# A change to a kernel

A Trainium2 kernel in raw Bass. Each change is traced through the code before it is run; then its result is given, and at the end why.

## The inputs

From the reference program:

~~~python
D_MODEL = 1024
BATCH = 1
SEQ = 512
DEPTH = 1
DEC_BATCH = 8
DEC_SEQ = 4
PAST_LEN = 512
PAGE_SIZE = 128
ATTN_W = D_MODEL // 2
POOL_W = D_MODEL - ATTN_W
HEAD_DIM = 64
QK_HEAD = 2 * HEAD_DIM
VAL_DIM = 2 * HEAD_DIM
N_HEADS = ATTN_W // VAL_DIM
QK_W = N_HEADS * QK_HEAD
POOL_WINDOWS = (2, 4, 8, 16)
N_POOL_GROUPS = len(POOL_WINDOWS)
POOL_GROUP_W = POOL_W // N_POOL_GROUPS
POOL_BUF = max(POOL_WINDOWS) - 1
IN_W = POOL_W + 2 * QK_W + N_HEADS * VAL_DIM
MIX_W = POOL_W + N_HEADS * VAL_DIM
N_EXPERTS = 32
TOP_K = 4
D_FF = D_MODEL
SWIGLU_LIMIT = 7.0
SWIGLU_ALPHA = 1.702
EXPERT_BLOCK = 128
Q_BLOCK = 128
RMS_EPS = 1e-6
NEG_INF = -1e30
kernel_name = 'hymba_pool_diffattn_moe_step'
_drawn_inputs = setup_inputs
def setup_inputs(seed: int = 0) -> dict:
    key = jax.random.key(seed)
    ks = jax.random.split(key, 26)
    f32 = jnp.float32
    n_pages = PAST_LEN // PAGE_SIZE
    n_used = DEC_BATCH * n_pages
    n_phys = n_used + max(1, n_used // 4)
    def nrm(k, shape, s):
        return jax.random.normal(k, shape, f32) * s
    page_table = jax.random.permutation(ks[5], n_phys)[:n_used].reshape(DEC_BATCH, n_pages).astype(jnp.int32)
    return {
        'x_prompt': nrm(ks[0], (BATCH, SEQ, D_MODEL), 1.0),
        'x_sample': nrm(ks[1], (DEC_BATCH, DEC_SEQ, D_MODEL), 1.0),
        'state_pool': nrm(ks[2], (DEPTH, DEC_BATCH, POOL_BUF, POOL_W), 1.0),
        'cache_k': nrm(ks[3], (DEPTH, n_phys, PAGE_SIZE, N_HEADS, QK_HEAD), 1.0),
        'cache_v': nrm(ks[4], (DEPTH, n_phys, PAGE_SIZE, N_HEADS, VAL_DIM), 1.0),
        'page_table': page_table,
        'norm1_g': 1.0 + nrm(ks[6], (DEPTH, D_MODEL), 0.02),
        'w_in': nrm(ks[7], (DEPTH, D_MODEL, IN_W), D_MODEL ** -0.5),
        'pool_w': nrm(ks[8], (DEPTH, N_POOL_GROUPS, POOL_GROUP_W, POOL_GROUP_W), POOL_GROUP_W ** -0.5),
        'pool_scale': 1.0 + nrm(ks[9], (DEPTH, POOL_W), 0.1),
        'lambda_q1': nrm(ks[10], (DEPTH, HEAD_DIM), 0.1),
        'lambda_k1': nrm(ks[11], (DEPTH, HEAD_DIM), 0.1),
        'lambda_q2': nrm(ks[12], (DEPTH, HEAD_DIM), 0.1),
        'lambda_k2': nrm(ks[13], (DEPTH, HEAD_DIM), 0.1),
        'subln_g': 1.0 + nrm(ks[14], (DEPTH, VAL_DIM), 0.02),
        'w_out': nrm(ks[15], (DEPTH, MIX_W, D_MODEL), MIX_W ** -0.5),
        'norm2_g': 1.0 + nrm(ks[16], (DEPTH, D_MODEL), 0.02),
        'router_w': nrm(ks[17], (DEPTH, D_MODEL, N_EXPERTS), D_MODEL ** -0.5),
        'router_b': nrm(ks[18], (DEPTH, N_EXPERTS), 0.01),
        'w1': nrm(ks[19], (DEPTH, N_EXPERTS, D_MODEL, 2 * D_FF), D_MODEL ** -0.5),
        'b1': nrm(ks[20], (DEPTH, N_EXPERTS, 2 * D_FF), 0.01),
        'w2': nrm(ks[21], (DEPTH, N_EXPERTS, D_FF, D_MODEL), D_FF ** -0.5),
        'b2': nrm(ks[22], (DEPTH, N_EXPERTS, D_MODEL), 0.01),
        'normf_g': 1.0 + nrm(ks[23], (D_MODEL,), 0.02),
    }
def setup_inputs(seed=0):
    import zlib
    import numpy as np
    out = dict(_drawn_inputs(seed))
    spreads = {}
    factors = {'lambda_q1': 3.948, 'b1': 8.0, 'b2': 8.0, 'normf_g': 2.903}
    for name, (base, spread) in spreads.items():
        noise = np.random.default_rng([zlib.crc32(name.encode()), seed]).standard_normal(out[name].shape)
        drawn = base * np.exp(spread * noise) if base else spread * noise
        out[name] = jnp.asarray(drawn.astype(out[name].dtype))
    for name, factor in factors.items():
        out[name] = (out[name] * factor).astype(out[name].dtype)
    return out
~~~

## The kernel

This version passes the check below. Parts that the changes do not touch are left out, as marked.

~~~python
from contextlib import ExitStack
import numpy as np
import concourse.bass as bass
from concourse import mybir
ALU = mybir.AluOpType
ACT = mybir.ActivationFunctionType
F32 = mybir.dt.float32
F32R = mybir.dt.float32r
I32 = mybir.dt.int32
U32 = mybir.dt.uint32
AX = mybir.AxisListType.X
P = 128
D = 1024
SEQ = 512
NB = 8
NS = 4
NTOK = SEQ + NB * NS
TILES = [(0, 128), (128, 128), (256, 128), (384, 128), (512, 32)]
NT = len(TILES)
H = 4
HD = 64
# ... lines 22 to 27 left out
KT = D // P
# ... lines 29 to 33 left out
SLOPES = [2.0 ** (-8.0 * (h + 1) / H) for h in range(H)]
MASKED = 1e34
RAW, RING = 4, 4
CH = 2048
# ... lines 38 to 40 left out
TABLE = NE + 3
SPARE = NE + 2
UNUSED = 65536.0
A_V, A_QT, A_KT, A_DIST = 0, 2560, 4736, 6912
# ... lines 45 to 51 stand in the diff
A_RT, A_TRI, A_CUM = 5376, 5888, 10240
A_LAM, A_GSUB = 12864, 13120
ARENA = 13312
SLOT_H = (0, 1, 3, 4, 2)
# ... lines 56 to 110 left out
def build(nc, a):
# ... lines 112 to 117 left out
    with ExitStack() as ctx:
        def sb(name, shape, dt=F32):
            return ctx.enter_context(nc.sbuf_tensor(name, shape, dt))
        def sem(name):
            return ctx.enter_context(nc.semaphore(name))
        raw = sb("raw", [P, RAW, CH])
# ... lines 124 to 132 left out
        st = sb("stats", [P, 64])
# ... lines 134 to 149 left out
        ps = ctx.enter_context(nc.psum_tensor("ps", [P, 8, 512], F32))
        def A(at, *shape):
            n = int(np.prod(shape))
            v = ar[:, at:at + n]
            if len(shape) == 2:
                v = v.rearrange("p (a b) -> p a b", a=shape[0])
            if len(shape) == 3:
                v = v.rearrange("p (a b c) -> p a b c", a=shape[0], b=shape[1])
            return v
        ident = cst[:, C_ID:C_ID + P]
        lamv, gsub = A(A_LAM, 4 * HD), A(A_GSUB, P)
        slots = A(6784, P)
        rbias, lgt, sel, oh4, kv4 = A(A_RT, NE), A(A_RT + 32, NE), A(A_RT + 64, NT, NE), A(A_RT + 224, 4, NE), A(A_RT + 352, 4, NE)
        before = A(A_CUM, NT + 1, NE)
        tri, ones = A(A_TRI, P), A(A_TRI + P, P)
        iota = cst[:, C_IOTA:C_IOTA + 640]
        v_nat, q_t, k_t = A(A_V, NT, 512), A(A_QT, H, NTOK), A(A_KT, H, NTOK)
        dist, dist_s = A(A_DIST, 512), A(A_DIST + 512, 576)
        k_nat, u_smp = A(A_KN, NT, 512), A(A_US, 512)
        u_nat = raw[:, 3, :].rearrange("p (t n) -> p t n", t=4)
        band = A(A_BAND, 4, 3, P)
        sband = A(A_BAND + 1536, 4, 2, 32)
        x_buf = raw[:, 1, :].rearrange("p (a n) -> p a n", a=2)
        xn, g1 = [raw[:, 2, 0:D], A(A_XN, D)], raw[:, 2, D:2 * D]
# ... lines 174 to 184 stand in the diff
        g2, h2_t, rw = A(A_G2, D), A(A_H2T, 2, D), A(A_RW, KT, NE)
        h2 = raw[:, 3, :].rearrange("p (a n) -> p a n", a=2)
        sq1, sq2 = A(A_SQ1, D), A(A_SQ2, D)
# ... lines 188 to 193 stand in the diff
            return src.rearrange("p h (b x) -> p h b x", x=32)[:, :, :, 0:NS]
        x_hi, x_lo = t_hi[:, :, 0:P], t_lo[:, :, 0:P]
        act_hi, act_lo = t_hi[:, :, P:2 * P], t_lo[:, :, P:2 * P]
        neglam = st[:, 0:1]
        s_x = [sem(f"x_loaded{i}") for i in range(2)]
        s_cst = sem("constants_loaded")
        s_g1 = sem("g1_loaded")
        s_late = sem("pool_inputs_loaded")
        s_raw = [sem(f"raw_loaded{i}") for i in range(RAW)]
        s_hi, s_lo = sem("hi_done"), sem("lo_done")
        s_pad, s_ss, s_rt, s_xn, s_tp = sem("pads_zeroed"), sem("squares_summed"), sem("root_done"), sem("xn_done"), sem("xn_transposed")
        s_th, s_tl = sem("xt_hi_done"), sem("xt_lo_done")
        s_dve, s_act_c, s_pool_c = sem("dve_chain"), sem("act_chain"), sem("pool_chain")
        s_bh, s_lam, s_lame = sem("bias_rounded"), sem("lambda_dots"), sem("lambda_exps")
        s_z, s_ze = sem("z_unit_done"), sem("z_unit_out")
        s_kt, s_kte = sem("k_transposed"), sem("kt_out")
        s_d, s_de, s_po, s_ph, s_pl = sem("pool_diff"), sem("pool_diff_out"), sem("pool_lin"), sem("pool_hi"), sem("pool_lo")
        s_sc, s_sb, s_mx, s_e = sem("scores_done"), sem("scores_biased"), sem("max_done"), sem("exp_done")
        s_a, s_atr, s_ate, s_pv = sem("weights_done"), sem("weights_transposed"), sem("weights_t_out"), sem("pv_done")
        s_os, s_or, s_on, s_ot, s_oh_, s_ol = (sem(n) for n in ("o_squares", "o_root", "o_normed", "o_transposed", "o_hi", "o_lo"))
        s_pg = [sem(f"pages_loaded{i}") for i in range(3)]
        s_qb, s_kp, s_kc, s_sss = sem("q_blocks"), sem("pages_used"), sem("page_t_out"), sem("sample_scores")
        s_smx, s_se, s_sa, s_ptr, s_pe = (sem(n) for n in ("sample_max", "sample_exp", "sample_weights", "sample_wt", "sample_wt_out"))
# ... lines 217 to 222 stand in the diff
        s_bs = sem("bias_selector")
        s_pc = sem("chunk_multiplied")
        s_g, s_s, s_l, s_t, s_ac = sem("glu_clamped"), sem("sigmoid_done"), sem("lin_clamped"), sem("gated"), sem("act_done")
        s_at, s_ah, s_al = sem("act_transposed"), sem("act_hi_done"), sem("act_lo_done")
        s_ye, s_sca = sem("y_out"), sem("rows_scattered")
# ... lines 228 to 234 stand in the diff
            return PRO + W1C + PER * (m - 1)
        def second(m):
            return PRO + W1C + PER * m + W1C
        EXTRA = PRO + PER * NE
        assert EXTRA % RAW == 0 and EXTRA % RING == 0 and PRO % RAW == 0
        def slot_count(g, off):
            return g * 2, off
        class Chunks:
# ... lines 243 to 246 left out
            def slot(self, j):
                return (self.base + j) % RING
# ... lines 249 to 266 left out
        def _(sp):
# ... lines 268 to 273 left out
            def load_pro(g):
# ... lines 275 to 277 left out
                sp.dma_start(raw[:, 0, :].rearrange("p (k n) -> p k n", k=KT), src).then_inc(s_raw[0], 16)
            load_x(0)
            sp.dma_start(g1, a["norm1_g"].to_broadcast([P, D])).then_inc(s_g1, 16)
# ... lines 281 to 287 left out
            for half in range(2):
                rows = slice(NE * half, NE * half + NE)
                sp.dma_start(ar[rows, 0:2 * D], a["b1"][0]).then_inc(s_cst, 16)
                sp.dma_start(ar[rows, 2 * D:3 * D], a["b2"][0]).then_inc(s_cst, 16)
            for i, n in enumerate(("lambda_q1", "lambda_k1", "lambda_q2", "lambda_k2")):
                sp.dma_start(lamv[:, i * HD:(i + 1) * HD], a[n].to_broadcast([P, HD])).then_inc(s_cst, 16)
# ... lines 294 to 300 left out
            sp.wait_ge(s_xn, NT)
# ... lines 302 to 307 left out
            def load_pages(cache, b, s):
                if s == 0:
                    sp.wait_ge(s_lo, PRO)
                if s == 1:
                    sp.wait_ge(s_po, 4)
                if s >= 3:
                    sp.wait_ge(s_kp, H * (s - 2))
# ... lines 315 to 321 left out
            def load_expert(ck, j, e, k, second_half):
                if second_half:
                    src = a["w2"][0][bass.ds(e, 1), 256 * k:256 * k + 256, :].rearrange("a (k p) n -> p (a k) n", p=P)
                    dst = raw[:, ck.raw_slot(j), :].rearrange("p (k n) -> p k n", k=2)
                else:
                    src = a["w1"][0][bass.ds(e, 1), P * k:P * k + P, :].rearrange("a p n -> (a p) n")
                    dst = raw[:, ck.raw_slot(j), :]
                return sp.dma_start(dst, src).then_inc(s_raw[ck.raw_slot(j)], 16)
            start = Chunks(PRO, 0)
            for j in range(W1C):
                if j == 0:
                    sp.wait_ge(s_kp, 2 * NB * H)
                if j == 3:
                    sp.wait_ge(s_h2t, NT)
                    sp.wait_ge(s_h2d, 16 * NT)
# ... lines 337 to 366 left out
            sp.dma_start(raw[:, 3, 0:D], a["normf_g"].rearrange("(a n) -> a n", a=1).to_broadcast([P, D])).then_inc(s_gf, 16)
            y_rows = y_dram.rearrange("(t k) d -> t (k d)", k=TOPK)
            for t, (r, n) in enumerate(TILES):
                sp.dma_start(choices[t][0:n, :], y_rows[r:r + n, :]).then_inc(s_fy[t], 16)
            y_out = [(a["y_prompt"].rearrange("b t d -> (b t) d"), 128 * t) for t in range(4)] + [(a["y_sample"].rearrange("b t d -> (b t) d"), 0)]
# ... lines 372 to 378 stand in the diff
        def _(pool):
            pool.memset(t_hi[:, :, NTOK:640].bitcast(F32), 0.0)
            pool.memset(t_lo[:, :, NTOK:640].bitcast(F32), 0.0)
# ... lines 382 to 385 left out
            pool.dma_start(a["new_pool_prompt"][0, 0], u_nat[P - BUF:P, 3, :]).then_inc(s_ust, 16)
            pool.dma_start(a["new_pool_sample"][0, :, BUF - NS:BUF, :], u_smp[0:32, :]).then_inc(s_ust, 16)
            pool.dma_start(a["new_pool_sample"][0, :, 0:BUF - NS, :], a["state_pool"][0, :, NS:BUF, :]).then_inc(s_outp, 16)
            def store(nat, prompt, sample):
                pool.dma_start(a[prompt][0, 0].rearrange("(t p) h d -> p t (h d)", p=P), nat[:, 0:4, :]).then_inc(s_outp, 16)
                pool.dma_start(a[sample][0].rearrange("b t h d -> (b t) (h d)"), nat[0:32, 4, :]).then_inc(s_outp, 16)
            pool.wait_ge(s_ze, LAST_UNIT[5])
# ... lines 393 to 404 stand in the diff
                pool.dma_start(h_res[0:n, SLOT_H[t], :], src[r:r + n, :]).then_inc(signal, 16)
            reload_x(0, s_xr[0])
            reload_x(1, s_xr[0])
            pool.wait_ge(s_qb, 2)
            pool.wait_ge(s_sss, NB * H)
            reload_x(2, s_xr[1])
            reload_x(3, s_xr[1])
            pool.dma_start(g2, a["norm2_g"].to_broadcast([P, D])).then_inc(s_late2, 16)
# ... lines 413 to 415 left out
            pool.wait_ge(s_kp, 2 * NB * H)
            reload_x(4, s_xr[2])
            for t, (r, n) in enumerate(TILES):
# ... lines 419 to 422 left out
            pool.wait_ge(s_lge, NT)
            pool.wait_ge(s_tab, 3)
            pool.wait_ge(s_h2d, 16 * NT)
            def alone():
                pool.sem_inc(s_carry, 1)
            def make_onehot(m, column, rows, chain):
# ... lines 429 to 435 left out
                for t in range(NT):
                    last = pool.tensor_scalar(onehot[:, t, :], rows, rank_c[:, t:t + 1], None, ALU.is_equal)
                last.then_inc(s_ohd, 1)
# ... lines 439 to 450 left out
            def gated(m, half):
# ... lines 452 to 456 left out
                pool.tensor_tensor(tmp[:, cols], glu[:, cols], sig[:, cols], ALU.mult).then_inc(s_t, 1)
# ... lines 458 to 460 left out
                pool.tensor_tensor(act[:, cols], tmp[:, cols], lin[:, cols], ALU.mult).then_inc(s_ac, 1)
# ... lines 462 to 492 left out
            def further(e, r, i):
# ... lines 494 to 499 left out
                for half in range(2):
                    gated(i + NE, half)
                scatter(i + NE, SPARE, chain + 3)
# ... lines 503 to 508 stand in the diff
                n = TILES[t][1]
                act_e.wait_ge(s_gm, t + 1)
                act_e.activation(gate[0:n, t, :], top[0:n, 0:4], ACT.Exp, bias=st[0:n, 44:45], accum_out=st[0:n, 45:46]).then_inc(s_ge, 1)
            def split_hi(slot_raw, slot, loaded):
                act_e.wait_ge(s_raw[slot_raw], loaded)
                act_e.activation(hi[:, slot, :], raw[:, slot_raw, :], ACT.Copy).then_inc(s_hi, 1)
            def pro_hi(g):
                if g >= RING:
                    act_e.wait_ge(s_z, LAST_UNIT[g - RING])
                split_hi(0, g % RING, 16 * (g + 1))
            def norm1_sums(t):
                n = TILES[t][1]
                act_e.wait_ge(s_x[t % 2], 16 * (t // 2 + 1))
                act_e.activation(sq1[0:n, :], x_buf[0:n, t % 2, :], ACT.Square, accum_out=st[0:n, 2 + t:3 + t]).then_inc(s_ss, 1)
                act_e.wait_ge(s_ss, t + 1)
                act_e.activation(st[0:n, 8 + t:9 + t], st[0:n, 2 + t:3 + t], ACT.Sqrt, scale=1.0 / D, bias=eps[0:n]).then_inc(s_rt, 1)
            act_e.wait_ge(s_g1, 32)
            norm1_sums(0)
            for t, (_, n) in enumerate(TILES):
                if t + 1 < NT:
                    norm1_sums(t + 1)
                act_e.wait_ge(s_tp, t + 1)
                if t == 0:
                    act_e.wait_ge(s_pad, 1)
                src = ps[:, 2 * (t % 2):2 * (t % 2) + 2, :].rearrange("p b (k c) -> p (b k) c", c=P)[:, :, 0:n]
# ... lines 534 to 542 stand in the diff
            for i, (c, kind, t, part) in enumerate(UNITS):
# ... lines 544 to 550 stand in the diff
                    h = 2 * (c - 2) + t
                    n = NTOK // 2
                    act_e.activation(q_t[:, h, n * part:n * part + n], ps[:, bank, 0:n], ACT.Copy, scale=HD ** -0.5).then_inc(s_ze, 1)
                else:
                    n = TILES[t][1]
                    col = 256 * (c % 2)
                    dst = {"u": u_nat, "k": k_nat, "v": v_nat}[kind]
                    dst = u_smp[0:n, col:col + 256] if kind == "u" and t == 4 else dst[0:n, t, col:col + 256]
                    act_e.activation(dst, ps[0:n, bank, 0:256], ACT.Copy).then_inc(s_ze, 1)
                if i + 1 in LAST_UNIT:
                    pro_hi(LAST_UNIT.index(i + 1) + RING)
            def pool_diff(g):
                act_e.wait_ge(s_d, g + 1)
                if g >= 2:
                    act_e.wait_ge(s_po, g - 1)
                act_e.activation(d_t[g % 2][:, 0:512], ps[:, 2 * (g % 2), :], ACT.Copy)
                act_e.activation(d_t[g % 2][:, 512:544], ps[:, 2 * (g % 2) + 1, 0:32], ACT.Copy).then_inc(s_de, 1)
            def pool_hi(g):
                act_e.wait_ge(s_po, g + 1)
                b = 4 + 2 * (g % 2)
                act_e.activation(t_hi[:, g, 0:512], ps[:, b, :], ACT.Copy, scale=psc[:, g:g + 1])
                act_e.activation(t_hi[:, g, 512:544], ps[:, b + 1, 0:32], ACT.Copy, scale=psc[:, g:g + 1]).then_inc(s_ph, 1)
# ... lines 573 to 578 left out
            def o_root(i, n):
                act_e.wait_ge(s_os, i + 1)
                act_e.activation(st[0:n, 28:32], st[0:n, 28:32], ACT.Sqrt, scale=1.0 / P, bias=eps[0:n]).then_inc(s_or, 1)
            def o_hi(i):
                act_e.wait_ge(s_ot, i + 1)
                src = ps[:, 7, :].rearrange("p (h c) -> p h c", c=P)
                if i < 4:
                    act_e.activation(t_hi[:, 4:8, P * i:P * i + P], src, ACT.Copy).then_inc(s_oh_, 1)
                else:
                    act_e.activation(sample_cols(t_hi, i - 4), every_32(src), ACT.Copy).then_inc(s_oh_, 1)
            def weights_t(i):
# ... lines 590 to 593 left out
                act_e.activation(at_sb[:, i % 2, 0:nk], ps[:, 4 + i % 2, 0:nk], ACT.Copy).then_inc(s_ate, 1)
            for i in range(17):
                if i < 16:
                    nk = P * (i // 4 + 1)
                    act_e.wait_ge(s_mx, i + 1)
                    for c in range(2):
                        w = pr[:, 2 * (i % 2) + c, 0:nk]
                        e = act_e.activation(w, w, ACT.Exp, bias=st[:, 20 + 2 * (i % 2) + c:21 + 2 * (i % 2) + c],
                                             accum_out=st[:, 24 + 2 * (i % 2) + c:25 + 2 * (i % 2) + c])
                    e.then_inc(s_e, 1)
                if i >= 1:
                    weights_t(i - 1)
                    if i >= 6 and i % 4 == 2:
# ... lines 607 to 622 stand in the diff
            start = Chunks(PRO, 0)
            def norm2_sums(t):
                n = TILES[t][1]
                act_e.wait_ge(s_he, 4 * t + 4)
                act_e.activation(sq2[0:n, :], h_res[0:n, SLOT_H[t], :], ACT.Square, accum_out=st[0:n, 36 + t:37 + t]).then_inc(s_n2, 1)
                act_e.wait_ge(s_n2, t + 1)
                act_e.activation(st[0:n, 36 + t:37 + t], st[0:n, 36 + t:37 + t], ACT.Sqrt, scale=1.0 / D, bias=eps[0:n]).then_inc(s_r2, 1)
            def h2_out(t):
                n = TILES[t][1]
# ... lines 632 to 635 left out
                act_e.activation(h2_t[:, t % 2, :].rearrange("p (k c) -> p k c", c=P)[:, :, 0:n], src, ACT.Copy).then_inc(s_h2e, 1)
# ... lines 637 to 655 left out
            def expert_hi(ck, j):
                act_e.wait_ge(s_pc, ck.number(j) - PRO - RING + 1)
                split_hi(ck.raw_slot(j), ck.slot(j), ck.loaded(j))
            def rows_hi(m, src_sem, done, dst):
                act_e.wait_ge(src_sem, m + 1)
                src = ps[:, 6:8, :].rearrange("p b (k c) -> p (b k) c", c=P)
                act_e.activation(dst, src, ACT.Copy).then_inc(done, 1)
            def selector(dst, e):
                return act_e.activation(dst[:], cst[0:2 * NE, bass.ds(C_EYE + e, 1)].to_broadcast([2 * NE, P]), ACT.Copy)
            def sigmoid(m, half):
# ... lines 666 to 669 left out
                act_e.activation(sig[:, cols], glu[:, cols], ACT.Sigmoid, scale=ALPHA).then_inc(s_s, 1)
            def y_out(m, done):
# ... lines 672 to 674 left out
                act_e.activation(y_sb, ps[:, 4:6, :].rearrange("p b n -> p (b n)"), ACT.Copy).then_inc(s_ye, 1)
# ... lines 676 to 716 left out
            def further(e, r, i):
# ... lines 718 to 725 left out
                rows_hi(i + NE, s_at, s_ah, act_hi)
                for j in range(W1C, PER):
                    expert_hi(ck, j)
                y_out(i + NE, ck.number(PER) - PRO)
# ... lines 730 to 740 stand in the diff
            def link(ins):
                chain[0] += 1
                ins.then_inc(s_dve, 1)
                v.wait_ge(s_dve, chain[0])
            def split_lo(slot_raw, slot, hi_done):
                v.wait_ge(s_hi, hi_done)
                v.tensor_tensor(lo[:, slot, :], raw[:, slot_raw, :], hi[:, slot, :].bitcast(F32), ALU.subtract).then_inc(s_lo, 1)
            def pro_lo(g):
                split_lo(0, g % RING, g + 1)
            def norm1_rows(t):
                n = TILES[t][1]
                v.wait_ge(s_rt, t + 1)
                link(v.reciprocal(st[0:n, 2 + t:3 + t], st[0:n, 8 + t:9 + t]))
                if t >= 2:
                    v.wait_ge(s_tp, t - 1)
                v.scalar_tensor_tensor(out=xn[t % 2][0:n, :], in0=x_buf[0:n, t % 2, :], scalar=st[0:n, 2 + t:3 + t], in1=g1[0:n, :],
                                       op0=ALU.mult, op1=ALU.mult).then_inc(s_xn, 1)
            v.wait_ge(s_g1, 32)
            norm1_rows(0)
            for t, (_, n) in enumerate(TILES):
                if t + 1 < NT:
# ... lines 762 to 765 left out
                if t in (0, 3):
                    pro_lo(t // 3)
            pro_lo(2)
            pro_lo(3)
            v.wait_ge(s_cst, 16 * 13)
            v.wait_ge(s_bh, 1)
            v.scalar_tensor_tensor(out=bias_r[:], in0=bias_r[:].bitcast(F32), scalar=cst[0:2 * NE, C_NEGM:C_NEGM + 1],
                                   in1=ar[0:2 * NE, 0:3 * D], op0=ALU.mult, op1=ALU.add).then_inc(s_bh, 1)
# ... lines 774 to 779 stand in the diff
            link(v.tensor_scalar(st[:, 18:19], cst[:, C_M1:C_M1 + 1], neglam, cst[:, C_M0:C_M0 + 1], ALU.mult, ALU.add))
            link(v.tensor_scalar(gsub, gsub, 1.0 - LAMBDA_INIT, None, ALU.mult))
            def k_out(hp):
                v.wait_ge(s_kt, hp + 1)
                for hh in range(2):
# ... lines 785 to 791 stand in the diff
            k_out(1)
            pro_lo(11)
            for g in range(4):
                v.wait_ge(s_ph, g + 1)
                b = 4 + 2 * (g % 2)
                v.scalar_tensor_tensor(out=t_lo[:, g, 0:512], in0=ps[:, b, :], scalar=psc[:, g:g + 1],
                                       in1=t_hi[:, g, 0:512].bitcast(F32), op0=ALU.mult, op1=ALU.subtract)
                v.scalar_tensor_tensor(out=t_lo[:, g, 512:544], in0=ps[:, b + 1, 0:32], scalar=psc[:, g:g + 1],
                                       in1=t_hi[:, g, 512:544].bitcast(F32), op0=ALU.mult, op1=ALU.subtract).then_inc(s_pl, 1)
            def o_norm(i, n):
# ... lines 802 to 807 left out
                v.tensor_reduce(st[0:n, 28:32], o_sq[0:n].rearrange("p (h c) -> p h c", c=P), AX, ALU.add).then_inc(s_os, 1)
# ... lines 809 to 811 left out
                v.tensor_tensor(ov, ov, gsub[0:n].unsqueeze(1).to_broadcast([n, 4, P]), ALU.mult).then_inc(s_on, 1)
            def o_lo(i):
                v.wait_ge(s_oh_, i + 1)
                src = ps[:, 7, :].rearrange("p (h c) -> p h c", c=P)
                if i < 4:
                    v.tensor_tensor(t_lo[:, 4:8, P * i:P * i + P], src, t_hi[:, 4:8, P * i:P * i + P].bitcast(F32), ALU.subtract).then_inc(s_ol, 1)
                else:
                    v.tensor_tensor(sample_cols(t_lo, i - 4), every_32(src), sample_cols(t_hi, i - 4).bitcast(F32), ALU.subtract).then_inc(s_ol, 1)
            def bias_max(i):
# ... lines 821 to 824 left out
                for c in range(2):
                    e = v.scalar_tensor_tensor(out=pr[:, p2 + c, 0:nk], in0=dist[:, 384 - P * qt:384 - P * qt + nk], scalar=-SLOPES[h],
                                               in1=ps[:, p2 + c, 0:nk], op0=ALU.mult, op1=ALU.add)
                e.then_inc(s_sb, 1)
                v.wait_ge(s_sb, i + 1)
                v.tensor_reduce(st[:, 20 + p2:22 + p2], pr[:, p2:p2 + 2, 0:nk], AX, ALU.max, negate=True).then_inc(s_mx, 1)
            def weights(i):
# ... lines 832 to 834 left out
                link(v.reciprocal(st[:, 24 + p2:26 + p2], st[:, 24 + p2:26 + p2]))
                link(v.tensor_tensor(st[:, 25 + p2:26 + p2], st[:, 25 + p2:26 + p2], neglam, ALU.mult))
                if i >= 2:
                    v.wait_ge(s_atr, i - 1)
                link(v.tensor_scalar(aa[:, i % 2, 0:nk], pr[:, p2, 0:nk], st[:, 24 + p2:25 + p2], None, ALU.mult))
# ... lines 840 to 845 stand in the diff
            for i in range(16):
# ... lines 847 to 852 stand in the diff
                if i % 4 == 2 and i >= 6:
                    o_lo(i // 4 - 1)
# ... lines 855 to 867 stand in the diff
                                       in1=ps[:, 4 + t, :], op0=ALU.mult, op1=ALU.add)
                link(v.scalar_tensor_tensor(out=s_smp[:, t, 512:544], in0=dist_s[:, 512 + 32 * t:544 + 32 * t], scalar=cst[:, C_SLOPE:C_SLOPE + 1],
                                            in1=ps[:, 3 + 3 * t, 0:32], op0=ALU.mult, op1=ALU.add))
                v.tensor_reduce(st[:, 32 + t:33 + t], s_smp[:, t, :], AX, ALU.max, negate=True).then_inc(s_smx, 1)
                v.wait_ge(s_se, t + 1)
                link(v.reciprocal(st[:, 34 + t:35 + t], st[:, 34 + t:35 + t]))
                link(v.tensor_tensor(st[:, 34 + t:35 + t], st[:, 34 + t:35 + t], st[:, 18:19], ALU.mult))
# ... lines 875 to 880 stand in the diff
                wn = ps[0:32, 2 + 3 * t, 0:P].rearrange("p (x c q) -> p x c q", c=2, q=NS)
                pn = p_t[0:32, t, 4, :].rearrange("p (x q) -> p x q", q=NS)
                link(v.tensor_copy(pn, wn[:, :, 0, :]))
                for k in range(4):
                    v.tensor_tensor(p_t[:, t, k, :].rearrange("p (x q) -> p x q", q=NS), p_t[:, t, k, :].rearrange("p (x q) -> p x q", q=NS), w[:, k, :, 1, :], ALU.add)
                v.tensor_tensor(pn, pn, wn[:, :, 1, :], ALU.add).then_inc(s_pe, 1)
            def residual(t, chunks=range(4)):
                n = TILES[t][1]
                v.wait_ge(s_xr[t // 2], 16 if t == 4 else 32)
                for c in chunks:
                    i = 4 * t + c
                    v.wait_ge(s_w, i + 1)
                    dst = h_res[0:n, SLOT_H[t], 256 * c:256 * c + 256]
                    v.tensor_tensor(dst, ps[0:n, 3 + i % 2, 0:256], dst, ALU.add).then_inc(s_he, 1)
            def norm2(t):
# ... lines 896 to 901 left out
                v.scalar_tensor_tensor(out=h2[0:n, t % 2, :], in0=h_res[0:n, SLOT_H[t], :], scalar=st[0:n, 36 + t:37 + t], in1=g2[0:n, :],
                                       op0=ALU.mult, op1=ALU.mult).then_inc(s_h2, 1)
            def choose(t):
# ... lines 905 to 911 left out
                v.tensor_scalar(st[0:n, 44:45], top[0:n, 0:1], -1.0, None, ALU.mult).then_inc(s_gm, 1)
# ... lines 913 to 925 left out
                v.tensor_scalar(gate[0:n, t, :], gate[0:n, t, :], st[0:n, 46:47], None, ALU.mult).then_inc(s_sel, 1)
# ... lines 927 to 930 left out
            v.wait_ge(s_kp, NB * H + 4 * H)
# ... lines 932 to 942 left out
            v.wait_ge(s_kp, 2 * NB * H)
# ... lines 944 to 961 left out
            v.tensor_copy(cnt[0:1, 0:NE], ps[0:1, 0, NT * NE:(NT + 1) * NE]).then_inc(s_tab, 1)
# ... lines 963 to 967 left out
            def indices(m, column, link_at):
                v.wait_ge(s_ix, m + 1)
                v.tensor_scalar(unused[:], ps[:, 6, 0:2], 0.0, UNUSED, ALU.is_equal, ALU.mult).then_inc(s_dve, 1)
# ... lines 971 to 973 left out
            def rows_lo(m, hi_sem, done, dst, dst_hi):
                v.wait_ge(hi_sem, m + 1)
                src = ps[:, 6:8, :].rearrange("p b (k c) -> p (b k) c", c=P)
                v.tensor_tensor(dst, src, dst_hi.bitcast(F32), ALU.subtract).then_inc(done, 1)
# ... lines 978 to 1023 left out
            def further(e, r, i):
# ... lines 1025 to 1030 left out
                    clamp(i + NE, half, ck.number(W1C) - PRO)
                rows_lo(i + NE, s_ah, s_al, act_lo, act_hi)
                for j in range(W1C, PER):
                    expert_lo(ck, j)
# ... lines 1035 to 1056 stand in the diff
            def x_transposed(t):
                n = TILES[t][1]
                pe.wait_ge(s_xn, t + 1)
                if t >= 2:
                    pe.wait_ge(s_tl, t - 1)
                for k in range(KT):
                    last = pe.transpose(ps[:, 2 * (t % 2) + k // 4, P * (k % 4):P * (k % 4) + n], xn[t % 2][0:n, P * k:P * k + P], ident[0:n, 0:n])
                last.then_inc(s_tp, 1)
            def three(out, lhs, rhs, start, stop):
                for q, (l, r) in enumerate(((lhs[0], rhs[0]), (lhs[0], rhs[1]), (lhs[1], rhs[0]))):
                    last = pe.matmul(out, l, r, start=start and q == 0, stop=stop and q == 2)
                return last
            def k_transposes(hp):
# ... lines 1070 to 1072 left out
                for hh in range(2):
# ... lines 1074 to 1076 left out
                    last = pe.transpose(ps[:, 2 * hh + 1, 0:32], k_nat[0:32, 4, cols], ident[0:32, 0:32])
                last.then_inc(s_kt, 1)
# ... lines 1079 to 1081 left out
            for i, (c, kind, t, part) in enumerate(UNITS):
# ... lines 1083 to 1089 left out
                for k in range(KT):
                    if kind == "q":
                        n = NTOK // 2
                        last = three(ps[:, bank, 0:n], [y[:, k, P * t:P * t + P] for y in w],
                                     [y[:, k, n * part:n * part + n] for y in (t_hi, t_lo)], k == 0, k == KT - 1)
                    else:
                        last = three(ps[:, bank, 0:256], [y[:, k, P * t:P * t + P] for y in (t_hi, t_lo)],
                                     [y[:, k, :] for y in w], k == 0, k == KT - 1)
                last.then_inc(s_z, 1)
# ... lines 1099 to 1116 left out
            def linear(g):
# ... lines 1118 to 1122 left out
                pe.matmul(ps[:, b + 1, 0:32], pw[:, g, :], d_t[g % 2][:, 512:544], start=True, stop=True).then_inc(s_po, 1)
# ... lines 1124 to 1131 left out
            def scores(i):
                qt, h = i // 4, i % 4
                nk = P * (qt + 1)
                if i >= 2:
                    pe.wait_ge(s_sb, i - 1)
                for c in range(2):
                    rows = slice(HD * c, HD * c + HD)
                    last = pe.matmul(ps[:, 2 * (i % 2) + c, 0:nk], q_t[rows, h, P * qt:P * qt + P], k_t[rows, h, 0:nk], start=True, stop=True)
                last.then_inc(s_sc, 1)
            def o_transposes(i, n):
                pe.wait_ge(s_on, i + 1)
                if i:
                    pe.wait_ge(s_ol, i)
                for h in range(H):
                    last = pe.transpose(ps[:, 7, P * h:P * h + n], o_nat[0:n, P * h:P * h + P], ident[0:n, 0:n])
                last.then_inc(s_ot, 1)
# ... lines 1148 to 1150 left out
            for i in range(17):
                if i < 16:
# ... lines 1153 to 1155 left out
                    if i >= 2:
                        pe.wait_ge(s_ate, i - 1)
                    for k in range(i // 4 + 1):
                        last = pe.transpose(ps[:, 4 + i % 2, P * k:P * k + P], aa[:, i % 2, P * k:P * k + P], ident)
                    last.then_inc(s_atr, 1)
                if i >= 1:
                    qt, h = (i - 1) // 4, (i - 1) % 4
                    if h == 0 and qt:
                        o_transposes(qt - 1, P)
                    pe.wait_ge(s_ate, i)
# ... lines 1166 to 1172 stand in the diff
                    pe.wait_ge(s_pg[b % 3], 64 * (b // 3 + 1))
                if m >= 3:
                    pe.wait_ge(s_kc, m - 2)
                for k in range(PAGES):
# ... lines 1177 to 1191 stand in the diff
            def sample_transposes(t):
                pe.wait_ge(s_sa, t + 1)
                pe.wait_ge(s_kc, NB * H)
                for k in range(PAGES):
                    pe.transpose(ps[:, t, P * k:P * k + P], s_smp[:, t, P * k:P * k + P], ident)
                pe.transpose(ps[0:32, 2 + 3 * t, 0:P], s_smp[:, t, 512:544], ident).then_inc(s_ptr, 1)
            def sample_values(b):
# ... lines 1199 to 1203 left out
                for h in range(H):
                    x = 5 * 64 * t + NS * (H * (b % 4) + h)
                    rows = slice(32 * (b % 4), 32 * (b % 4) + 32)
# ... lines 1207 to 1212 left out
            def out_product(t, chunks=range(4)):
                pe.wait_ge(s_ol, t + 1 if t < 4 else 6)
                for c in chunks:
# ... lines 1216 to 1221 left out
                    for k in range(KT):
                        last = three(ps[:, 3 + i % 2, 0:256], [y[:, k, P * t:P * t + P] for y in (t_hi, t_lo)],
                                     [y[:, k, :] for y in w], k == 0, k == KT - 1)
                    last.then_inc(s_w, 1)
            def h2_transposes(t):
# ... lines 1227 to 1230 left out
                for k in range(KT):
                    last = pe.transpose(ps[:, k // 4, P * (k % 4):P * (k % 4) + n], h2[0:n, t % 2, P * k:P * k + P], ident[0:n, 0:n])
                last.then_inc(s_h2t, 1)
            def router(t):
# ... lines 1235 to 1239 left out
                for k in range(KT):
                    last = pe.matmul(ps[0:n, 2 + 3 * (t % 2), 0:NE], hv[:, k, 0:n], rw[:, k, :], start=k == 0, stop=k == KT - 1)
                last.then_inc(s_lg, 1)
# ... lines 1243 to 1267 left out
            pe.wait_ge(s_sel, NT)
            pe.matmul(ps[:, 0, 0:(NT + 1) * NE], ones, before.rearrange("p t e -> p (t e)"), start=True, stop=False)
            last = pe.matmul(ps[:, 0, 0:NT * NE], tri, sel.rearrange("p t e -> p (t e)"), start=False, stop=True)
            last.then_inc(s_rk, 1)
            pe.wait_ge(s_tab, 3)
            def index_product(m):
                pe.wait_ge(s_ohd, m + 1)
                for t in range(NT):
                    last = pe.matmul(ps[:, 6, 0:2], onehot[:, t, :], vals_c[:, t, :], start=t == 0, stop=t == NT - 1)
                last.then_inc(s_ix, 1)
            def row_transposes(src, wait, value, done):
                pe.wait_ge(wait, value)
                for k in range(KT):
                    last = pe.transpose(ps[:, 6 + k // 4, P * (k % 4):P * (k % 4) + P], src[:, P * k:P * k + P], ident)
                last.then_inc(done, 1)
# ... lines 1283 to 1288 left out
            def expert_chunk(ck, j, lhs, k, banks, first_k, bias):
# ... lines 1290 to 1292 left out
                for kk in range(tiles):
                    row = tiles * k + kk
                    for q, (l, r) in enumerate(((0, hi), (0, lo), (1, hi))):
                        for b in range(banks):
                            at = 512 * (banks * kk + b)
                            last = pe.matmul(ps[:, base_bank + b, :], lhs[l][:, row, :], r[:, ck.slot(j), at:at + 512],
                                             start=first_k and kk == 0 and q == 0, stop=False)
                if bias is not None:
                    pick, col = bias
                    for b in range(banks):
                        last = pe.matmul(ps[:, base_bank + b, :], pick[:], bias_r[:, col + 512 * b:col + 512 * b + 512], start=False, stop=True)
                last.then_inc(s_pc, 1)
# ... lines 1305 to 1390 left out
~~~

## The check

Each version is built for the chip and then run in the instruction-level simulator with its race detector on. The run must end, and the outputs must be finite and agree with the reference within bounds. A version can fail by a data race, a semaphore race, a deadlock, NaN or inf, wrong values, a read of memory that it has not written, or a refusal by the build. The simulator fills memory that was never written with NaN and refuses most reads of bytes that still belong to an earlier tile. The race detector takes semaphore waits and drains, with what follows from them, as order. Queue order serves between TensorE's matmuls and transposes, except in the row-tile case below; on another engine it does not order a compute instruction's write after an earlier compute instruction's read, whatever the distance. It also counts as data races, when nothing orders them, two engines on one PSUM bank and 32-partition quadrant, reads included; two matmuls from different row tiles of one tiling mode into one bank and quadrant; and two Pool instructions in which different Q7 cores both read or both write the same 16 partitions, the cores being counted from each operand's start partition. A wait on an engine's compute instruction covers its earlier compute instructions. Most reads of SBUF or PSUM bytes last written under another tensor's name are refused, padding included.

## Change 1, to the kernel above

~~~diff
--- before.py
+++ after.py
@@ -45,7 +45,7 @@
 A_KN, A_BAND, A_US = 8000, 10560, 12352
 A_XN, A_SQ1 = 8000, 9024
 A_P, A_A, A_AT, A_ON, A_SQ = 8000, 10048, 11072, 12096, 12608
-A_QB, A_S, A_PT = 9216, 10240, 11328
+A_S, A_PT = 10240, 11328
 A_H, A_XG, A_OH = 0, 5120, 6144
 A_ACT, A_G, A_SIG, A_L, A_Y, A_TMP = 7168, 8192, 9216, 10240, 11264, 12288
 A_G2, A_H2T, A_SQ2, A_RW = 8192, 6144, 9216, 5120
@@ -174,11 +174,11 @@
         state, pw = raw[:, 1, 0:512], raw[:, 1, 512:1024].rearrange("p (g n) -> p g n", g=4)
         d_t = [raw[:, 1, 1024:1568], raw[:, 2, 0:544]]
         page = raw[:, 0:3, :].rearrange("p s (a n) -> p (s a) n", a=4)
-        kt_s = raw[:, 3, 0:1536].rearrange("p (a n) -> p a n", a=3)
+        kt_s, q_blk = raw[:, 3, 0:1024].rearrange("p (a n) -> p a n", a=2), raw[:, 3, 1024:2048].rearrange("p (a n) -> p a n", a=32)
         pr = A(A_P, 4, 512)
         aa, at_sb = A(A_A, 2, 512), A(A_AT, 2, 512)
         o_nat, o_sq = A(A_ON, 512), A(A_SQ, 512)
-        q_blk, s_smp, p_t = A(A_QB, 32, 32), A(A_S, 2, 544), A(A_PT, 2, 5, 64)
+        s_smp, p_t = A(A_S, 2, 544), A(A_PT, 2, 5, 64)
         p_cols = A(A_PT, 2 * 5 * 64 + 32)
         h_res, xg, onehot = A(A_H, NT, D), A(A_XG, D), A(A_OH, NT, P)
         act, glu, sig, lin, y_sb, tmp = (A(v, D) for v in (A_ACT, A_G, A_SIG, A_L, A_Y, A_TMP))
@@ -188,6 +188,8 @@
         eps = cst[:, C_EPS:C_EPS + 1]
         choices = [A(A_XG, 4 * D), A(A_XG + 4 * D, 4 * D)]
         choices += [y[:, i:i + 2, :].rearrange("p s n -> p (s n)").bitcast(F32) for y, i in ((hi, 0), (hi, 2), (lo, 0))]
+        def y_fin(t):
+            return raw[:, t // 2, D * (t % 2):D * (t % 2) + D]
         def sample_cols(y, t):
             return y[:, 4:8, 512 + 16 * t:528 + 16 * t].rearrange("p h (b q) -> p h b q", q=NS)
         def every_32(src):
@@ -217,6 +219,7 @@
         s_xr, s_w, s_he = [sem(f"x_reloaded{i}") for i in range(3)], sem("w_out_unit"), sem("h_unit")
         s_n2, s_r2, s_h2, s_h2d, s_h2t, s_h2e, s_lg, s_lge = (sem(n) for n in ("n2_squares", "n2_root", "h2_done", "h2_stored", "h2_transposed", "h2t_out", "router_done", "logits_out"))
         s_gm, s_ge, s_sel, s_rk, s_tab = sem("gate_max"), sem("gate_exp"), sem("selected"), sem("ranks"), sem("tables_done")
+        s_pcz = sem("p_columns_zeroed")
         s_late2 = sem("router_inputs_loaded")
         s_ohd, s_ix, s_ixe, s_gat = sem("onehot_done"), sem("index_product"), sem("index_out"), sem("rows_gathered")
         s_xt, s_xh, s_xl = sem("rows_transposed"), sem("rows_hi"), sem("rows_lo")
@@ -228,7 +231,7 @@
         s_fy = [sem(f"choices_loaded{i}") for i in range(NT)]
         s_gf, s_fs, s_fr, s_fo = sem("gf_loaded"), sem("final_squares"), sem("final_root"), sem("final_done")
         s_out, s_outp, s_ust = sem("outputs_stored"), sem("caches_stored"), sem("u_stored")
-        s_fc = sem("final_chain")
+        s_fc, s_fk, s_fn = sem("final_reciprocal"), sem("gated_sum_chain"), sem("final_normalised")
         s_carry = sem("carries_waits")
         block = ctx.enter_context(nc.Block())
         def first(m):
@@ -372,7 +375,7 @@
             for t, (r, n) in enumerate(TILES):
                 sp.wait_ge(s_fo, t + 1)
                 dst, o = y_out[t]
-                sp.dma_start(dst[o:o + n, :], raw[0:n, t // 2, D * (t % 2):D * (t % 2) + D]).then_inc(s_out, 16)
+                sp.dma_start(dst[o:o + n, :], y_fin(t)[0:n, :]).then_inc(s_out, 16)
             sp.wait_ge(s_out, 16 * NT)
             sp.wait_ge(s_outp, 16 * 5)
         @block.gpsimd
@@ -393,12 +396,14 @@
             store(k_nat, "new_k_prompt", "new_k_sample")
             pool.wait_ge(s_ze, LAST_UNIT[7])
             store(v_nat, "new_v_prompt", "new_v_sample")
+            pool.wait_ge(s_ust, 32)
+            pool.wait_ge(s_po, 4)
+            pool.memset(q_blk, 0.0).then_inc(s_qb, 1)
             pool.wait_ge(s_a, 16)
             pool.wait_ge(s_pv, 16)
             pool.wait_ge(s_ate, 16)
             pool.wait_ge(s_outp, 16 * 5)
-            pool.memset(p_cols, 0.0)
-            pool.memset(q_blk, 0.0).then_inc(s_qb, 1)
+            pool.memset(p_cols, 0.0).then_inc(s_pcz, 1)
             def reload_x(t, signal):
                 src, r = x_in[t]
                 n = TILES[t][1]
@@ -503,6 +508,10 @@
                 pool.wait_ge(s_sca, i * 16 + 16 * (NE + 1))
                 pool.sem_inc(s_carry, 1)
             further_blocks(pool, further)
+            pool.wait_ge(s_gf, 16)
+            for t, (_, n) in enumerate(TILES):
+                pool.wait_ge(s_fn, t + 1)
+                pool.tensor_tensor(y_fin(t)[0:n, :], y_fin(t)[0:n, :], raw[0:n, 3, 0:D], ALU.mult).then_inc(s_fo, 1)
         @block.scalar
         def _(act_e):
             def gate_exp(t):
@@ -534,9 +543,10 @@
                 act_e.activation(t_hi[:, :, P * t:P * t + n], src, ACT.Copy).then_inc(s_th, 1)
                 if t in (0, 3):
                     pro_hi(t // 3)
-            def biases_and_lambda():
+            def biases():
                 act_e.wait_ge(s_cst, 16 * 13)
                 act_e.activation(bias_r[:], ar[0:2 * NE, 0:3 * D], ACT.Copy).then_inc(s_bh, 1)
+            def lambda_exps():
                 act_e.wait_ge(s_lam, 1)
                 act_e.activation(st[:, 16:18], st[:, 14:16], ACT.Exp).then_inc(s_lame, 1)
                 act_e.wait_ge(s_bh, 2)
@@ -544,7 +554,9 @@
                 if i in (1, 3):
                     pro_hi(2 + i // 2)
                 if i == NT + 1:
-                    biases_and_lambda()
+                    biases()
+                if i == 2 * NT:
+                    lambda_exps()
                 act_e.wait_ge(s_z, i + 1)
                 bank = 4 + i % 4
                 if kind == "q":
@@ -607,16 +619,17 @@
                         o_hi(i // 4 - 1)
                     if i % 4 == 0:
                         o_root(i // 4 - 1, P)
-            o_hi(3)
             act_e.wait_ge(s_ust, 32)
             def sample_exp(t):
                 act_e.wait_ge(s_smx, t + 1)
                 act_e.activation(s_smp[:, t, :], s_smp[:, t, :], ACT.Exp, bias=st[:, 32 + t:33 + t], accum_out=st[:, 34 + t:35 + t]).then_inc(s_se, 1)
             for m in range(NB * H):
                 act_e.wait_ge(s_kp, m + 1)
-                if m >= 3:
-                    act_e.wait_ge(s_sss, m - 2)
-                act_e.activation(kt_s[:, m % 3, :], ps[:, m % 3, :], ACT.Copy).then_inc(s_kc, 1)
+                if m >= 2:
+                    act_e.wait_ge(s_sss, m - 1)
+                act_e.activation(kt_s[:, m % 2, :], ps[:, m % 3, :], ACT.Copy).then_inc(s_kc, 1)
+                if m == 5:
+                    o_hi(3)
                 if m == 20:
                     sample_exp(0)
             sample_exp(1)
@@ -730,11 +743,18 @@
                 act_e.wait_ge(s_sca, i * 16 + 16 * (NE + 1))
                 act_e.sem_inc(s_carry, 1)
             further_blocks(act_e, further)
+            def normalised(t):
+                n = TILES[t][1]
+                act_e.wait_ge(s_fc, t + 1)
+                act_e.activation(y_fin(t)[0:n, :], h_res[0:n, SLOT_H[t], :], ACT.Copy, scale=st[0:n, 50 + t:51 + t]).then_inc(s_fn, 1)
             for t, (_, n) in enumerate(TILES):
                 act_e.wait_ge(s_fs, t + 1)
                 act_e.activation(raw[0:n, 3, D:2 * D], h_res[0:n, SLOT_H[t], :], ACT.Square, accum_out=st[0:n, 50 + t:51 + t]).then_inc(s_fr, 1)
                 act_e.wait_ge(s_fr, 2 * t + 1)
                 act_e.activation(st[0:n, 50 + t:51 + t], st[0:n, 50 + t:51 + t], ACT.Sqrt, scale=1.0 / D, bias=eps[0:n]).then_inc(s_fr, 1)
+                if t >= 1:
+                    normalised(t - 1)
+            normalised(NT - 1)
         @block.vector
         def _(v):
             chain = [0]
@@ -774,6 +794,7 @@
             lv = lamv.rearrange("p (a b n) -> p a b n", a=2, b=2)
             link(v.tensor_tensor(lv[:, :, 0, :], lv[:, :, 0, :], lv[:, :, 1, :], ALU.mult))
             v.tensor_reduce(st[:, 14:16], lv[:, :, 0, :], AX, ALU.add).then_inc(s_lam, 1)
+            pro_lo(4)
             v.wait_ge(s_lame, 1)
             link(v.tensor_tensor(neglam, st[:, 17:18], st[:, 16:17], ALU.subtract))
             link(v.tensor_scalar(neglam, neglam, LAMBDA_INIT, None, ALU.subtract))
@@ -785,7 +806,7 @@
                     v.tensor_copy(k_t[:, 2 * hp + hh, 0:512], ps[:, 2 * hh, :])
                     last = v.tensor_copy(k_t[:, 2 * hp + hh, 512:544], ps[:, 2 * hh + 1, 0:32])
                 last.then_inc(s_kte, 1)
-            for g in range(RING, 10):
+            for g in range(RING + 1, 10):
                 pro_lo(g)
             k_out(0)
             pro_lo(10)
@@ -840,6 +861,14 @@
                 v.scalar_tensor_tensor(out=aa[:, i % 2, 0:nk], in0=pr[:, p2 + 1, 0:nk], scalar=st[:, 25 + p2:26 + p2],
                                        in1=aa[:, i % 2, 0:nk], op0=ALU.mult, op1=ALU.add).then_inc(s_a, 1)
                 v.wait_ge(s_a, i + 1)
+            def sample_queries():
+                v.wait_ge(s_qb, 1)
+                for h in range(H):
+                    for c in range(2):
+                        rows = slice(HD * c, HD * c + HD)
+                        dst = q_blk.rearrange("p (b h) n -> p b h n", h=H)[rows, :, h, 8 * h + 4 * c:8 * h + 4 * c + 4]
+                        last = v.tensor_copy(dst, q_t[rows, h, 512:544].rearrange("p (b q) -> p b q", q=NS))
+                last.then_inc(s_qb, 1)
             v.wait_ge(s_outp, 16 * 5)
             v.wait_ge(s_ust, 32)
             bias_max(0)
@@ -847,6 +876,8 @@
                 if i + 1 < 16:
                     bias_max(i + 1)
                 weights(i)
+                if i == 2:
+                    sample_queries()
                 if i % 4 == 0 and i >= 4:
                     v.wait_ge(s_pv, i)
                     o_norm(i // 4 - 1, P)
@@ -855,13 +886,6 @@
             v.wait_ge(s_pv, 16)
             o_norm(3, P)
             o_lo(3)
-            v.wait_ge(s_qb, 1)
-            for h in range(H):
-                for c in range(2):
-                    rows = slice(HD * c, HD * c + HD)
-                    dst = q_blk.rearrange("p (b h) n -> p b h n", h=H)[rows, :, h, 8 * h + 4 * c:8 * h + 4 * c + 4]
-                    last = v.tensor_copy(dst, q_t[rows, h, 512:544].rearrange("p (b q) -> p b q", q=NS))
-            last.then_inc(s_qb, 1)
             def sample_softmax(t):
                 v.wait_ge(s_sss, 16 * (t + 1))
                 v.scalar_tensor_tensor(out=s_smp[:, t, 0:512], in0=dist_s[:, 0:512], scalar=cst[:, C_SLOPE:C_SLOPE + 1],
@@ -875,6 +899,7 @@
                 v.tensor_scalar(s_smp[:, t, :], s_smp[:, t, :], st[:, 34 + t:35 + t], None, ALU.mult).then_inc(s_sa, 1)
             def sample_weights(t):
                 v.wait_ge(s_ptr, t + 1)
+                v.wait_ge(s_pcz, 1)
                 w = ps[:, 0 + t, :].rearrange("p (k x c q) -> p k x c q", k=4, c=2, q=NS)
                 for k in range(4):
                     e = v.tensor_copy(p_t[:, t, k, :].rearrange("p (x q) -> p x q", q=NS), w[:, k, :, 0, :])
@@ -1035,22 +1060,23 @@
                 v.wait_ge(s_sca, i * 16 + 16 * (NE + 1))
                 v.sem_inc(s_carry, 1)
             further_blocks(v, further)
-            v.wait_ge(s_gf, 16)
-            for t, (_, n) in enumerate(TILES):
+            def gated_sum(t):
+                n = TILES[t][1]
                 v.wait_ge(s_fy[t], 16)
                 rows = choices[t].rearrange("p (k d) -> p k d", k=TOPK)
                 h = h_res[0:n, SLOT_H[t], :]
                 for k in range(TOPK):
                     e = v.scalar_tensor_tensor(out=h, in0=rows[0:n, k, :], scalar=gate[0:n, t, k:k + 1], in1=h, op0=ALU.mult, op1=ALU.add)
                     if k < TOPK - 1:
-                        e.then_inc(s_fc, 1)
-                        v.wait_ge(s_fc, 4 * t + k + 1)
+                        e.then_inc(s_fk, 1)
+                        v.wait_ge(s_fk, 3 * t + k + 1)
                 e.then_inc(s_fs, 1)
+            gated_sum(0)
+            for t, (_, n) in enumerate(TILES):
+                if t + 1 < NT:
+                    gated_sum(t + 1)
                 v.wait_ge(s_fr, 2 * t + 2)
                 v.reciprocal(st[0:n, 50 + t:51 + t], st[0:n, 50 + t:51 + t]).then_inc(s_fc, 1)
-                v.wait_ge(s_fc, 4 * t + 4)
-                v.scalar_tensor_tensor(out=raw[0:n, t // 2, D * (t % 2):D * (t % 2) + D], in0=h, scalar=st[0:n, 50 + t:51 + t],
-                                       in1=raw[0:n, 3, 0:D], op0=ALU.mult, op1=ALU.mult).then_inc(s_fo, 1)
         @block.tensor
         def _(pe):
             pe.wait_ge(s_g1, 32)
@@ -1166,7 +1192,6 @@
                     for k in range(qt + 1):
                         last = pe.matmul(ps[:, 6, P * h:P * h + P], at_sb[:, (i - 1) % 2, P * k:P * k + P], v_nat[:, k, P * h:P * h + P], start=k == 0, stop=k == qt)
                     last.then_inc(s_pv, 1)
-            o_transposes(3, P)
             def page_transposes(m):
                 b, h = m // H, m % H
                 if h == 0:
@@ -1177,15 +1202,18 @@
                     last = pe.transpose(ps[:, m % 3, P * k:P * k + P], page[:, PAGES * (b % 3) + k, P * h:P * h + P], ident)
                 last.then_inc(s_kp, 1)
             pe.wait_ge(s_qb, 2)
-            pe.wait_ge(s_ol, 4)
+            pe.wait_ge(s_sb, 16)
+            pe.wait_ge(s_ate, 16)
             page_transposes(0)
             for m in range(NB * H):
                 b, h = m // H, m % H
+                if m == 5:
+                    o_transposes(3, P)
                 if m + 1 < NB * H:
                     page_transposes(m + 1)
                 pe.wait_ge(s_kc, m + 1)
                 rows = slice(32 * (b % 4), 32 * (b % 4) + 32)
-                pe.matmul(ps[rows, 4 + b // 4, :], q_blk[:, m, :], kt_s[:, m % 3, :], start=h == 0, stop=h == H - 1,
+                pe.matmul(ps[rows, 4 + b // 4, :], q_blk[:, m, :], kt_s[:, m % 2, :], start=h == 0, stop=h == H - 1,
                           tile_position=(0, 32 * (b % 4)))
                 pe.matmul(ps[rows, 3 + 3 * (b // 4), 0:32], q_blk[:, m, :], k_t[:, h, 512:544], start=h == 0, stop=h == H - 1,
                           tile_position=(0, 32 * (b % 4))).then_inc(s_sss, 1)
~~~

### Trace

1. Hunks in order.
- Arena: `A_QB` dropped.
- `kt_s` shrinks to 2 slots, `raw[:,3,0:1024]`; `q_blk` moves to `raw[:,3,1024:2048]` as [32,32].
- `y_fin(t)` names `raw[:, t//2, ...]`; new semaphores `s_pcz`, `s_fk`, `s_fn`; the SP store uses `y_fin`.
- Pool: `q_blk` memset moves up behind `s_ust>=32`, `s_po>=4`; `p_cols` memset increments `s_pcz`.
- Pool tail: multiplies `y_fin` by `raw[:,3,0:D]`, increments `s_fo`.
- ACT: `biases()` at i=6, `lambda_exps()` at i=10.
- ACT sample loop: `kt_s[m%2]`, `s_sss>=m-1`, `o_hi(3)` at m=5.
- ACT tail: `normalised(t)`.
- DVE: `pro_lo(4)` ahead of the `s_lame` wait; `sample_queries()` at i=2; `s_pcz` wait; `gated_sum` pipelined.
- PE: `o_transposes(3)` at m=5; `s_ol>=4` replaced by `s_sb>=16`, `s_ate>=16`; `kt_s[m%2]`.

2. `q_blk` memset against `u_nat`, which fills `raw[:,3,:]`. Its readers are the `s_ust` store (16+16=32, awaited) and, presumably, the pool-difference matmuls on PE, whose lines are left out. `s_po>=4` is the last `linear`, and `linear(g)` reads `d_t`, made from `s_d`; a wait on that PE instruction covers earlier ones. The ACT writes of `u_nat` precede `s_ze>=LAST_UNIT[7]`, which Pool awaited. DVE writes `q_blk` after `s_qb>=1`; `q_t` is covered through `s_sc` in `bias_max(0)`. PE awaits `s_qb>=2`. Closed.

3. `s_qb` no longer carries the old order. Before, Pool incremented it after `s_a>=16`, `s_pv>=16`, `s_ate>=16`, and DVE after `o_lo(3)`. Now 2 is reached at attention trip i=2. Every waiter on `s_qb>=2` needs checking.
- Pool: `reload_x(2)` also awaits `s_sss>=32`; `reload_x(0/1)` still follow `s_a`, `s_pv`, `s_ate` waits in Pool's program. `v_nat` (0..2560) under slots 0, 1: these reloads stand as before.
- PE: banks 0..2 held scores, freed by `s_sb>=16`; bank 3 likewise; banks 4, 5 are freed by `s_ate>=16`. All three closed.

4. Bank 6. Attention values for qt=3 go to `ps[:,6,128h:128h+128]`; `o_norm(3)` on DVE consumes them after `s_pv>=16`. The sample matmul writes `ps[rows, 3+3*(b//4), 0:32]`: b=4, m=16, bank 6. PE runs `o_transposes(3)` at m=5 with `pe.wait_ge(s_on, 4)`, the last instruction of `o_norm(3)`. So bank 6 is free by m=16.

5. Bank 7. `o_transposes(3)` awaits `s_on>=4`, `s_ol>=3`; `o_hi(3)` awaits `s_ot>=4`; `o_lo(3)` awaits `s_oh_>=4`. The next writer, `o_transposes(4)`, awaits `s_ol>=4` itself. ACT reads banks 0..2 meanwhile; no shared bank.

6. Deadlock question at m=5. PE: `o_transposes(3)` needs `o_norm(3)`, which needs `s_pv>=16` (done) and `s_or>=4` from `o_root(3)`, at i=16 in ACT's attention loop, before the sample loop. PE then issues `page_transposes(6)` awaiting `s_kc>=4`, and awaits `s_kc>=6`. ACT at m=5 awaits `s_kp>=6` (issued in PE trip 4) and `s_sss>=4` (trip 3), copies, then awaits `s_ot>=4`, already issued. DVE `o_lo(3)` completes and goes to `sample_softmax(0)`. No cycle.

7. Two `kt_s` slots. ACT m=2 writes slot 0 after `s_sss>=1`; the increment sits on the second matmul of trip 0, covering the first, the reader. m=17: slot 1, `s_sss>=16`, trip 15. m=31: `s_sss>=30`, trip 29, slot 1. First write against `u_nat`: `s_ust>=32` on ACT, and `s_kp>=1` covers the earlier PE reads. Bank reuse `s_kc>=m-2` is unchanged. At m=20 `sample_exp(0)` needs `s_sss>=16`, met.

8. `s_smp` at 10240..11328 overlaps `aa` (10048..11072) and `at_sb` (11072..12096). `sample_softmax(0)` follows `v.wait_ge(s_pv,16)` in DVE order, which covers the PE readers of both. `p_cols` (11328..12000) lies in `at_sb`; memset after `s_pv`, `s_ate`; `sample_weights` awaits `s_pcz`. PE's reads of the zero tail of `p_cols` follow `s_pe`, through DVE. Closed.

9. Later users of `raw[:,3]`: `h2` spans 0..2048 and now overlaps `q_blk`. `norm2(0)` writes `h2[:,0]`, over `kt_s`, as before. `norm2(1)` writes 1024..2048; the old `kt_s` slot 2 lay at 1024..1536 with the same readers, the trip matmuls. `q_blk` is read by the second matmul of trip 31 too. `norm2` reads `g2`, loaded by Pool after `s_sss>=32`, so the necessary `s_late2` wait implies it; the wait line is left out. Expert loads into slot 3 await `s_h2t`, `s_h2d`.

10. Other orders lost with `s_ol>=4`. `out_product` awaits `s_ol>=t+1` itself. Values keyed on `s_kp` no longer all imply `o_lo(3)`; `load_pages` uses `s_kp>=H*(s-2)` for `page` slots only. `s_kp>=64` and `s_sss>=32` come after `s_on>=4`. `sq2` at 9216 (old `q_blk`) and `g2` at 8192 overlay `pr`, finished with `s_a>=16`.

11. Lambda move. DVE: `s_bh>=1` from `biases()` at i=6, then `s_lam`, then `pro_lo(4)` awaiting `s_hi>=5`. `pro_hi(4)` runs after unit `LAST_UNIT[0]-1`. With NT=5 units per chunk that is i=4, which fits the constants `NT+1` and `2*NT`; `UNITS` is left out. Units 5..9 need chunk 1, unit 10.. chunks 2, 3, already split. ACT at i=10 awaits `s_lam`, independent of `s_lame`. No cycle even for a later `LAST_UNIT[0]` up to 10.

12. The `s_bh>=2` wait moves from i=6 to i=10. It guards `ar[0:64,0:3072]`, read by DVE, against ACT's writes of `v_nat` (0..2560) and `q_t` (2560..). Kind "q" uses `h = 2*(c-2)+t`, so c=2 is the first q chunk; chunks 0, 1 write `u_nat` and `u_smp` (12352). Ten u units occupy i=0..9, so the first q write is i=10, directly after `lambda_exps()`. The wait is in time. `lo` slot 0 in `pro_lo(4)`: `pro_hi(4)` awaited `s_z>=LAST_UNIT[0]`, passed on by `s_hi`.

13. Tail. DVE order: gs0, gs1, recip0, gs2, recip1, and so on. `s_fk` counts 3 per tile in order: 3t+k+1 holds. ACT: Square/Sqrt 0, Square/Sqrt 1, `normalised(0)` awaiting `s_fc>=1`. recip0 needs `s_fr>=2` only; recip1 needs `s_fr>=4`, before `normalised(0)`. gs2 follows recip0. recip4 needs `s_fr>=10`, reached after `normalised(2)`. No cycle. `s_fc` now has one increment per tile. `st[50+t]` read follows `s_fc`. The scratch `raw[3,D:2D]` writes: Sqrt t awaited `s_fr>=2t+1`, ordering Square t before Square t+1.

14. The removed `v.wait_ge(s_gf,16)`. Pool keeps it for reading `raw[3,0:D]`. Did it also order `y_fin` writes and `h_res`, `gate` use after the last experts? SP issues the `choices` loads after the `normf_g` load, so `s_fy[t]` inherits every wait SP made before either. ACT's `normalised` inherits this through `s_fc`. Completion of the `normf_g` DMA matters only for its bytes, disjoint from the Square scratch. `raw` slots 0..2 were last read by ACT and DVE splits, earlier than `s_fc` on DVE and than the expert matmuls.

15. Pool multiply: SBUF operands, fp32, all starting at partition 0, legal. Consecutive instructions read `raw[0:n,3,0:D]` with the same cores on the same partitions, n=32 included, and write disjoint columns. `s_fn>=t+1` orders the in-place read; SP awaits `s_fo`, incremented by Pool only. Values: (h·r)·g as before.

16. No fault follows from the printed lines. The riskiest new access is PE starting the sample phase before `o_norm(3)` has emptied bank 6, closed by `pe.wait_ge(s_on, i + 1)` at m=5; next is the first q write, closed by `act_e.wait_ge(s_bh, 2)` at i=10. The version is expected to pass, with remaining doubt in the left-out waits.

Verdict before the run: it passes the check (chance of passing: 77 in 100).

### Result

The version passed the check.

## Why change 1 passed

A near version failed with a data race:

~~~text
RaceCondition: Serialization hazard (Pool instruction with Q7 core 0 writing SBUF partitions 64-79 then Pool instruction with Q7 core 4 writing SBUF partitions 64-79): the earlier instruction is Pool instruction #25 and engine Pool is only synchronized with Pool instructions through #17 when the current instruction issues; two Q7 cores both reading, or both writing, the same 16 SBUF partitions at the same time can corrupt data and hang the Pool engine (seen on trn2 hardware). Make the Pool engine wait for the earlier instruction's completion before it issues the current one.
Earlier instruction:
[cut]
~~~

From that version to this one:

~~~diff
--- before.py
+++ after.py
@@ -400,11 +400,4 @@
             pool.wait_ge(s_po, 4)
             pool.memset(q_blk, 0.0).then_inc(s_qb, 1)
-            pool.wait_ge(s_qb, 1)
-            for h in range(H):
-                for c in range(2):
-                    rows = slice(HD * c, HD * c + HD)
-                    dst = q_blk.rearrange("p (b h) n -> p b h n", h=H)[rows, :, h, 8 * h + 4 * c:8 * h + 4 * c + 4]
-                    last = pool.tensor_copy(dst, q_t[rows, h, 512:544].rearrange("p (b q) -> p b q", q=NS))
-            last.then_inc(s_qb, 1)
             pool.wait_ge(s_a, 16)
             pool.wait_ge(s_pv, 16)
@@ -869,4 +862,12 @@
                                        in1=aa[:, i % 2, 0:nk], op0=ALU.mult, op1=ALU.add).then_inc(s_a, 1)
                 v.wait_ge(s_a, i + 1)
+            def sample_queries():
+                v.wait_ge(s_qb, 1)
+                for h in range(H):
+                    for c in range(2):
+                        rows = slice(HD * c, HD * c + HD)
+                        dst = q_blk.rearrange("p (b h) n -> p b h n", h=H)[rows, :, h, 8 * h + 4 * c:8 * h + 4 * c + 4]
+                        last = v.tensor_copy(dst, q_t[rows, h, 512:544].rearrange("p (b q) -> p b q", q=NS))
+                last.then_inc(s_qb, 1)
             v.wait_ge(s_outp, 16 * 5)
             v.wait_ge(s_ust, 32)
@@ -876,4 +877,6 @@
                     bias_max(i + 1)
                 weights(i)
+                if i == 2:
+                    sample_queries()
                 if i % 4 == 0 and i >= 4:
                     v.wait_ge(s_pv, i)
~~~

The most fragile place is the fill of `q_blk`, moved up into the attention loop. It holds because the eight copies in `sample_queries()` run on VectorE, behind `v.wait_ge(s_qb, 1)`, and PE reads `q_blk` only after `pe.wait_ge(s_qb, 2)`.

The near version issued the same copies as `pool.tensor_copy`. For c = 1, `rows` is partitions 64–127. The check counts Q7 cores from each operand's start partition, so core 0 writes partitions 64–79. The message pairs that with core 4 writing 64–79, an operand starting at partition 0. It reports Pool synchronized through #17, likely the `q_blk` memset, and names #25 as the earlier instruction: eight on, likely the last copy (h = 3, c = 1). The later instruction is cut; likely `pool.memset(p_cols, 0.0)`, whose waits are on `s_a`, `s_pv`, `s_ate`, `s_outp`, none on a Pool compute instruction.

The rule comes from the message and the check. The Trainium skill, "GPSIMD Engine Reference", agrees that consecutive Pool instructions are no barrier between cores. In the passing kernel the Pool memsets of `q_blk` and `p_cols` both start at partition 0, so each core keeps its partitions. On the chip: not run.

The trace in hindsight. Steps 2 to 4 decided it: `s_qb>=1` orders the VectorE copies, and `pe.wait_ge(s_on, i + 1)` at m=5 frees bank 6 before m=16. The Q7-core rule was tested only on the tail multiply in step 15; the memsets of `q_blk` and `p_cols` were not held against it, and step 2 names DVE as the writer of `q_blk` without saying that the partition-64 copies depend on that. Steps 2, 9, 11, 12 and 14 rested on left-out lines: the pool-difference readers, the `s_late2` wait, `UNITS`, the SP waits. In the simulator the pass settles the `s_bh>=2` timing, the `h2` overlap and the absence of a cycle.

To carry over. When copies or memsets are moved onto GpSimd, list each operand's start partition for neighbouring Pool instructions. A write starting at partition 64 followed by one that starts at 0 and reaches past partition 63 needs a wait on the first one's completion or an explicit drain between them, or the copy stays on VectorE.
